# A change to a kernel

A Trainium2 kernel in raw Bass. Each change is traced through the code before it is run; then its result is given, and at the end why.

## The inputs

From the reference program:

~~~python
D_MODEL = 1024
BATCH = 1
SEQ = 512
DEPTH = 2
GRID_W = 64
CTX_LEN = 256
D_MIX = D_MODEL
N_GROUPS_MIX = 4
GROUP_W = D_MIX // N_GROUPS_MIX
D_FF = 4 * D_MODEL
NORM_EPS = 1e-6
GN_EPS = 1e-5
CONV_K = 31
CONV_NORM_GROUPS = 4
RW_HEAD = 64
RW_HEADS = GROUP_W // RW_HEAD
RW_DECAY_LORA = 64
RW_A_LORA = 64
RW_GATE_LORA = 128
RW_LNX_EPS = 64e-5
POOL_WINDOWS = (2, 4, 8, 16)
POOL_CH = GROUP_W // len(POOL_WINDOWS)
MLA_HEADS = 4
MLA_NOPE = 64
MLA_ROPE = 32
MLA_V = 64
MLA_Q_RANK = 256
MLA_KV_RANK = 128
ROPE_BASE = 10000.0
Q_BLOCK = 128
N_CONV_IN = 2 * GROUP_W
N_POOL_IN = GROUP_W
N_Q_IN = MLA_Q_RANK
N_RW_IN = 3 * GROUP_W + RW_GATE_LORA + 2 * RW_DECAY_LORA + 2 * RW_A_LORA
N_KV_IN = MLA_KV_RANK + MLA_ROPE
OFF_POOL = N_CONV_IN
OFF_Q = OFF_POOL + N_POOL_IN
OFF_RW = OFF_Q + N_Q_IN
OFF_KV = OFF_RW + N_RW_IN
P_IN = OFF_KV + N_KV_IN
RW_R = 0
RW_K = GROUP_W
RW_V = 2 * GROUP_W
RW_G = 3 * GROUP_W
RW_W = RW_G + RW_GATE_LORA
RW_A = RW_W + 2 * RW_DECAY_LORA
~~~

The reference program's inputs, by name, type and shape:

~~~text
x: float32 [1, 512, 1024]
c: float32 [1, 1024]
ctx: float32 [1, 256, 1024]
c_ctx: float32 [1024]
ada_w: float32 [2, 1024, 6144]
ada_b: float32 [2, 6144]
norm1_g: float32 [2, 1024]
norm2_g: float32 [2, 1024]
w_in: float32 [2, 1024, 2336]
w_out: float32 [2, 1024, 1024]
conv_dw: float32 [2, 31, 256]
conv_db: float32 [2, 256]
conv_gn_g: float32 [2, 256]
conv_gn_b: float32 [2, 256]
conv_pw: float32 [2, 256, 256]
pool_w: float32 [2, 4, 64, 64]
pool_scale: float32 [2, 256]
rw_mu_prev: float32 [2, 1152]
rw_mu_next: float32 [2, 1152]
rw_w0: float32 [2, 2, 256]
rw_w2: float32 [2, 2, 64, 256]
rw_a0: float32 [2, 2, 256]
rw_a2: float32 [2, 2, 64, 256]
rw_g2: float32 [2, 128, 256]
rw_kk: float32 [2, 256]
rw_ka: float32 [2, 256]
rw_rk: float32 [2, 4, 64]
rw_lnx_g: float32 [2, 256]
rw_lnx_b: float32 [2, 256]
mla_qn_g: float32 [2, 256]
mla_wuq: float32 [2, 256, 384]
mla_kvn_g: float32 [2, 128]
mla_wukv: float32 [2, 128, 512]
mlp_w1: float32 [2, 1024, 4096]
mlp_w2: float32 [2, 4096, 1024]
final_g: float32 [1024]
~~~

## The kernel

This version passes the check below. Parts that the changes do not touch are left out, as marked.

~~~python
from contextlib import ExitStack
import numpy as np
import concourse.bass as bass
from concourse import mybir
F32 = mybir.dt.float32
F32R = mybir.dt.float32r
U32 = mybir.dt.uint32
ALU = mybir.AluOpType
ACT = mybir.ActivationFunctionType
AX_X = mybir.AxisListType.X
P = 128
D = 1024
KT = D // P
CTX, LAT = 256, 512
TOK = CTX + LAT
# ... lines 16 to 18 left out
C = 64
# ... lines 20 to 23 left out
NOPE, ROPE = 64, 32
QD = NOPE + ROPE
# ... lines 26 to 31 stand in the diff
SPL = 2
NORM_EPS, GN_EPS, LNX_EPS = 1e-6, 1e-5, 64e-5
C1 = float(-0.5 * np.exp(-0.5))
SCALE = float(QD) ** -0.5
T = TOK * 4
OFF_POOL, OFF_Q, OFF_RW, OFF_KV = 512, 768, 1024, 2176
IN_UNITS = ([(("q", i), OFF_Q + P * i) for i in range(2)] + [(("kv", 0), OFF_KV), (("rope", 0), OFF_KV + P)]
# ... lines 39 to 44 left out
    at, n = {}, 0
    for name, width in names:
        at[name] = n
# ... lines 48 to 53 left out
VEC_L = columns(VEC)
# ... lines 55 to 63 left out
class Steps:
    def __init__(self):
        self.n = 0
    def up(self):
        self.n += 1
        return 1
class Signal:
    def __init__(self, sem, keys):
        self.sem, self.at = sem, {k: n + 1 for n, k in enumerate(keys)}
class Slots:
    def __init__(self, tensor, full, free):
        self.tensor, self.sem_full, self.sem_free, self.n, self.at = tensor, full, free, 0, {}
    def claim(self, key):
        self.at[key] = self.n
        self.n += 1
        return self.slot(key)
    def slot(self, key):
        return self.tensor[:, self.at[key] % 2, :]
    def reused(self, key):
        return self.at[key] >= 2
    def use(self, key):
        return self.at[key] // 2 + 1
    def full(self, key):
        return self.sem_full[self.at[key] % 2]
    def free(self, key):
        return self.sem_free[self.at[key] % 2]
# ... lines 90 to 104 left out
def rwkv_schedule():
    order = front(0) + [("v", 0)]
    for i in range(4):
        chain, other = scan(i), front(i + 1) if i < 3 else []
        for n, step in enumerate(other):
# ... lines 110 to 114 left out
        if i % 2:
            order.append(("post", i // 2))
        if i == 1:
            order.append(("v", 1))
# ... lines 119 to 125 stand in the diff
        base = (nc.sbuf_base + 31) // 32 * 32
        class Region:
            def __init__(self, offset):
                self.o = offset
            def __call__(self, name, shape, dt=F32):
                size = (int(np.prod(shape[1:])) * 4 + 31) // 32 * 32
                assert self.o + size <= nc.sbuf_usable_end, (name, self.o + size)
                t = nc.alloc_sbuf_tensor_at(name, shape, dt, offset=self.o)
                self.o += size
                return t
        R = Region(base)
        actH, actL, act_at = [], [], []
        for g in range(4):
            act_at.append(R.o)
            actH.append(R(f"act_hi{g}", [P, 2, TOK], F32R))
            actL.append(R(f"act_lo{g}", [P, 2, TOK], F32R))
        raw = R("raw_weights", [P, RAW, KT, P])
        whi = R("weights_hi", [P, SPL, KT, P], F32R)
        wlo = R("weights_lo", [P, SPL, KT, P], F32R)
# ... lines 145 to 151 stand in the diff
        stat = R("softmax_stats", [P, 4, HEADS * TOK // P])
        z_at = R.o
        zt = R("z_tiles", [P, 7, TOK])
        zv = R("z_v", [P, 2, TOK + 2 * C])
        free0 = R.o
# ... lines 157 to 168 stand in the diff
        q_sb = R("q_low_rank", [P, 2, TOK])
        ckv = R("kv_low_rank", [P, TOK])
        krope = R("k_rope", [P, TOK])
        ltmp = R("low_rank_tmp", [P, TOK])
        lrin = R("low_rank_rinv", [P, TOK])
        cs = R("cos_sin", [P, 2, LAT])
# ... lines 175 to 189 stand in the diff
        R = Region(act_at[2])
        acc = R("conv_normed", [P, 2, TOK])
        ptmp = R("pool_tmp", [P, PWID])
        R = Region(free0)
# ... lines 194 to 209 left out
        R = Region(stat_at)
        SP = R("rw_s_decayed", [P, C])
        PC = R("rw_p_end", [P, 2, NC])
        R = Region(act_at[1] + T)
# ... lines 214 to 219 left out
        psB = es.enter_context(nc.psum_tensor("psB", [P, 2, 1024], F32))
        A = Slots(psA, [sem("a0_full"), sem("a1_full")], [sem("a0_free"), sem("a1_free")])
        B = Slots(psB, [sem("b0_full"), sem("b1_full")], [sem("b0_free"), sem("b1_free")])
        V = lambda l, name, i=0, n=1: vec[:, l * VEC_L["end"] + VEC_L[name] + i:][:, 0:n]
        DR = lambda name, i=0, n=1: der[:, DER[name] + i:DER[name] + i + n]
        K = lambda name, n, i=0: cst[:, CST[name] + i:CST[name] + i + n]
        ident, ones, bones = K("ident", P), K("ones", P), K("bones", P)
# ... lines 227 to 229 left out
        PSC = 256
        first = lambda l: 0 if l == 0 else CTX
# ... lines 232 to 238 stand in the diff
        ada_after = lambda l, j: ADA_AFTER.get(j, 0) if l == 0 else 0
        for g in range(GROUPS):
            for j in range(UPG):
                units += [("split", "mlp")] + [("ada", 1)] * ada_after(0, j)
        units += [("split", u[0]) for u in IN_UNITS] + [("split", "out")] * 8
        mlp0[1] = len(units)
        units += [("split", "mlp")] * (UPG * GROUPS)
        split_no, unit_of_split, n = {}, [], 0
        for i, (kind, _) in enumerate(units):
# ... lines 248 to 250 left out
        ada_no = {i: k for k, i in enumerate(i for i, u in enumerate(units) if u[0] == "ada")}
# ... lines 252 to 254 left out
        c_in = sem("constants_in")
        mix_in = sem("mixing_constants_in")
        rw_in = sem("rwkv_constants_in")
        x_in = sem("x_loaded")
        x_kept = sem("x_kept")
        out_done = sem("out_stored")
# ... lines 261 to 266 stand in the diff
        norms = [(l, n) for l in ls for n in (1, 2)] + [(DEPTH, 0)]
        nk = [(n, k) for n in norms for k in range(KT)]
# ... lines 269 to 271 left out
        rms = Signal(sem("rms_ready"), norms)
        mod_ready = Signal(sem("modulated"), nk[:-KT])
        act_hi = Signal(sem("act_hi_ready"), nk[:-KT])
        act_lo = Signal(sem("act_lo_ready"), nk[:-KT])
# ... lines 276 to 331 left out
        def _(pe):
# ... lines 333 to 344 left out
            def linear(n, key, c0, hi=H, lo=L, plus=0, slots=0, each=None):
                dst = A.claim(key)
                if A.reused(key):
# ... lines 348 to 360 stand in the diff
                    if B.reused(("norm", key)):
                        pe.wait_ge(B.free(("norm", key)), B.use(("norm", key)) - 1)
                pe.wait_ge(sq_ready.sem, sq_ready.at[key, k])
                m = span(B.slot(("norm", key)), ones, sq[:, k % 2, :], k == 0, k == KT - 1, c0)
                m.then_inc(sq_used.sem if k < KT - 1 else B.full(("norm", key)), 1)
            def small(pool, key, c0, pairs, part=slice(0, P)):
                dst = pool.claim(key)
                if pool.reused(key):
                    pe.wait_ge(pool.free(key), pool.use(key) - 1)
                for i, (lhsT, rhs) in enumerate(pairs):
# ... lines 371 to 406 stand in the diff
                pe.wait_ge(lr_sq.sem, lr_sq.at[l, 2])
                small(B, (l, "kvstat"), 0, [(ones, kT[:, 0, :])])
# ... lines 409 to 634 left out
                        pe.wait_ge(A.free((l, key, i)), A.use((l, key, i)))
                pe.wait_ge(y_lo.sem, y_lo.at[l, 1])
# ... lines 637 to 676 stand in the diff
            cp = lambda o, i, **k: act.activation(o, i, ACT.Copy, **k)
            def split_hi(n, plus=0, i_plus=0):
                i = unit_of_split[n]
                act.wait_ge(w_in[i % RAW], 16 * (i // RAW + 1) + i_plus)
                act.activation(whi[:, n % SPL], raw[:, i % RAW], ACT.Copy).then_inc(w_hi, 1)
            def ahead(n, key, plus=0, i_plus=0, last=False):
                act.wait_ge(A.full(key), A.use(key) + plus)
# ... lines 684 to 691 left out
            def norm_root(key, c0):
                act.wait_ge(B.full(("norm", key)), B.use(("norm", key)))
                src = B.slot(("norm", key))
                act.activation(rinv[:, c0:], src[:, PSC + c0:], ACT.Sqrt, scale=1.0 / D, bias=NORM_EPS)\
                    .then_inc(rms.sem, 1)
            def operand_hi(key, c0):
                for k in range(KT):
# ... lines 699 to 707 stand in the diff
                for k in range(KT):
                    if l == 0:
                        act.wait_ge(x_in, 16)
                    else:
                        key = (0, "mlp", 0, 8 + k)
# ... lines 713 to 718 stand in the diff
                    act.wait_ge(x_kept, 16)
                nz = 0
                for name, i in (u[0] for u in IN_UNITS):
# ... lines 722 to 734 left out
                    elif name == "z":
                        if nz >= 2:
                            act.wait_ge(z_mixed.sem, z_mixed.at[l, z_order[nz - 2]])
                        cp(wa[:, nz % 2, :], src[:, PSC:])
                        act.activation(z_of(i), src[:, PSC:], ACT.Identity, scale=DR("c0", i)).then_inc(A.free(key), 1)
                        nz += 1
                    elif name == "cg":
                        act.activation(wb[:, i, c0:], src[:, PSC + c0:], ACT.Tanh, scale=0.5).then_inc(A.free(key), 1)
                    elif name == "pool":
# ... lines 744 to 747 left out
                        cp(pp[:, i, PL:PL + LAT], src[:, PSC + CTX:]).then_inc(A.free(key), 1)
# ... lines 749 to 754 left out
                act.activation(ltmp[:, :], src[:, PSC:], ACT.Sqrt, scale=1.0 / P, bias=NORM_EPS).then_inc(lr_rms.sem, 1)
# ... lines 756 to 766 left out
                def softmax(i):
                    e = PSC + (CTX if au[l][i][1] < CTX // P else TOK)
                    act.wait_ge(rowmax.sem, rowmax.at[l, i])
                    act.activation(wa[:, i % 2, 0:e - PSC], psA[:, A.at[(l, "s", i)] % 2, PSC:e], ACT.Exp,
                                           scale=SCALE, bias=stat[:, 1, i:i + 1], accum_out=stat[:, 2, i:i + 1])\
# ... lines 772 to 800 left out
                for i in range(2):
                    act.wait_ge(conv_pre.sem, conv_pre.at[l, i])
                    act.activation(q_sb[:, i, c0:], acc[:, i, c0:], ACT.Tanh).then_inc(conv_th.sem, 1)
# ... lines 804 to 814 left out
                act.activation(zt[:, 5, :], zt[:, 5, :], ACT.Tanh).then_inc(l_lora.sem, 1)
                act.activation(zt[:, 4, c0:], zt[:, 4, c0:], ACT.Tanh, scale=0.5).then_inc(g_th.sem, 1)
                for what, i, *rest in RW:
                    j, d, p = i // 2, i % 2, i % 2
                    un, n_ = (l, j, d), rest[0] if rest else 0
                    if what == "kk":
                        if j:
                            act.wait_ge(prep.sem, prep.at[l, 0, 1])
                        act.activation(nkk[:, :], zt[:, 2 + j, :], ACT.Square, scale=V(l, "kk", j)).then_inc(kk_sq.sem, 1)
# ... lines 824 to 841 left out
                    elif what == "prep" and n_ == 0:
                        act.wait_ge(cum.sem, cum.at[un])
                        act.activation(b[:, 2, :], b[:, 1, :], ACT.Exp, scale=C1).then_inc(exps.sem, 1)
                        act.activation(b3[:, p, :], b[:, 1, :], ACT.Exp, scale=-C1).then_inc(exps.sem, 1)
                    elif what == "prep" and n_ == 1:
                        act.wait_ge(dk.sem, dk.at[un])
                        act.activation(b[:, 0, :], b[:, 0, :], ACT.Exp, scale=C1).then_inc(exps.sem, 1)
# ... lines 849 to 854 left out
                    elif what == "t" and n_:
                        act.wait_ge(A.full((un, "t", n_)), A.use((un, "t", n_)))
                        cp(Tc[:, :, :], chunks(A.slot((un, "t", n_))[:, PSC:])).then_inc(A.free((un, "t", n_)), 1)
# ... lines 858 to 871 left out
                act.wait_ge(A.free((l, "out", KT - 1)), A.use((l, "out", KT - 1)))
# ... lines 873 to 878 stand in the diff
                        done = 8 * (l * GROUPS + g0) + j + 1
                        act.wait_ge(A.full(key), A.use(key) + 8 * g)
                        src = A.slot(key)
                        if j < 8:
                            if j >= 2:
                                act.wait_ge(A.free((l, "mlp", g0, j - 2)), A.use((l, "mlp", g0, j - 2)) + 8 * g)
# ... lines 885 to 907 left out
        def _(dve):
            step = Steps()
            tt, ts, stt = dve.tensor_tensor, dve.tensor_scalar, dve.scalar_tensor_tensor
            def derive(l):
# ... lines 912 to 914 left out
                ts(DR("nkk", 0, 2), V(l, "kk", 0, 2), -1.0, None, ALU.mult)
                ts(DR("s1", 0, 2), V(l, "ka", 0, 2), 0.5, None, ALU.mult)
                ts(DR("s2", 0, 2), V(l, "ka", 0, 2), -0.5, 1.0, ALU.mult, ALU.add)
                ts(DR("hg", 0, 2), V(l, "cgg", 0, 2), 0.5, None, ALU.mult)
# ... lines 919 to 940 stand in the diff
                    tt(tb[:, k % 2, c0:], x[:, k, c0:], rinv[:, c0:], ALU.mult).then_inc(vector_step, step.up())
                    dve.wait_ge(vector_step, step.n)
                    for s_, t0, tn in reversed(segs(c0)):
                        i = ts(hb[:, k % 2, t0:t0 + tn], tb[:, k % 2, t0:t0 + tn], DR(name, 2 * k + s_),
                               mods[:, l, 8 * shift + k, s_:s_ + 1], ALU.mult, ALU.add)
                    i.then_inc(mod_ready.sem, 1)
            def add_gated(l, src, m, gate, c0, key):
                for s_, t0, tn in reversed(segs(c0)):
                    i = stt(x[:, m, t0:t0 + tn], src[:, PSC + t0:PSC + t0 + tn], mods[:, l, 8 * gate + m, s_:s_ + 1],
                            x[:, m, t0:t0 + tn], ALU.mult, ALU.add)
                i.then_inc(A.free(key), 1)
# ... lines 952 to 975 stand in the diff
                        for o, s_, t in ((1, 0, CTX - 1), (CTX + 1, CTX, LAT - 1)):
                            k = stt(z[:, o:o + t], p[:, s_:s_ + t], V(l, "mup", i), z[:, o:o + t], ALU.mult, ALU.add)
                        k.then_inc(vector_step, step.up())
                        nz += 1
# ... lines 980 to 983 left out
                    elif name == "cg":
                        dve.wait_ge(A.free(key), A.use(key))
                        ts(wb[:, i, c0:], wb[:, i, c0:], 0.5, 0.5, ALU.mult, ALU.add).then_inc(vector_step, step.up())
                    elif name == "cv":
# ... lines 988 to 992 left out
                        if l == 0:
                            tt(u_sb[:, i, 15:15 + CTX], src[:, PSC:PSC + CTX], wb[:, i, 0:CTX], ALU.mult)
# ... lines 995 to 1001 stand in the diff
                for i in range(2):
                    q = stt(q_sb[:, i, c0:], q_sb[:, i, c0:], V(l, "qn", i), lrin[:, c0:], ALU.mult, ALU.mult)
                q.then_inc(lr_normed.sem, 1)
                dve.wait_ge(lr_rms.sem, lr_rms.at[l, 1])
                dve.reciprocal(ltmp[:, :], ltmp[:, :]).then_inc(B.free((l, "kvstat")), 1)
                dve.wait_ge(B.free((l, "kvstat")), B.use((l, "kvstat")))
                stt(ckv[:, :], ckv[:, :], V(l, "kvn"), ltmp[:, :], ALU.mult, ALU.mult).then_inc(lr_normed.sem, 1)
                dve.wait_ge(mix_in, 48 * (l + 1))
                def rotate(key, o, signal, skey):
# ... lines 1011 to 1015 left out
                    tt(rtmp[rp, :], src[rp, PSC + CTX:], cs[rp, 1, :], ALU.mult).then_inc(B.free(key), 1)
                    tt(o, o, cs[rp, 0, :], ALU.mult).then_inc(vector_step, step.up())
                    dve.wait_ge(vector_step, step.n)
                    dve.wait_ge(B.free(key), B.use(key))
                    tt(o, o, rtmp[rp, :], ALU.add).then_inc(signal.sem, 1)
# ... lines 1021 to 1026 left out
                def tap(count):
                    for _ in range(count):
# ... lines 1029 to 1043 left out
                        k.then_inc(vector_step, step.up())
# ... lines 1045 to 1048 left out
                def maxima(i):
# ... lines 1050 to 1052 left out
                    dve.tensor_reduce(stat[:, 0, i:i + 1], src[:, PSC:e], AX_X, ALU.max, negate=True)\
                        .then_inc(vector_step, step.up())
                    dve.wait_ge(vector_step, step.n)
                    ts(stat[:, 1, i:i + 1], stat[:, 0, i:i + 1], SCALE, None, ALU.mult).then_inc(rowmax.sem, 1)
                def mixed(i):
                    h, q = au[l][i]
                    dve.wait_ge(A.free((l, "s", i)), A.use((l, "s", i)))
                    dve.reciprocal(stat[:, 3, i:i + 1], stat[:, 2, i:i + 1]).then_inc(vector_step, step.up())
# ... lines 1061 to 1088 left out
                for i in range(2):
# ... lines 1090 to 1094 left out
                    ts(acc[:, i, CTX:], ctap[:, i, o:o + LAT], 1.0, None, ALU.mult).then_inc(conv_sum.sem, 1)
# ... lines 1096 to 1101 left out
                for i in range(2):
                    dve.wait_ge(conv_std.sem, conv_std.at[l, i])
                    dve.reciprocal(q_sb[:, i, c0:], q_sb[:, i, c0:]).then_inc(B.free((l, "cvar", i)), 1)
                    dve.wait_ge(B.free((l, "cvar", i)), B.use((l, "cvar", i)))
                    tt(acc[:, i, c0:], acc[:, i, c0:], q_sb[:, i, c0:], ALU.mult).then_inc(vector_step, step.up())
# ... lines 1107 to 1120 left out
                for what, i, *rest in RW:
# ... lines 1122 to 1126 left out
                    up = lambda i_: K("up" if d == 0 else "lo", C, i_ * C)
# ... lines 1128 to 1150 left out
                    elif what == "prep" and n_ == 2:
# ... lines 1152 to 1155 left out
                        tt(ba, ba, zt[:, 2 + j, :], ALU.mult).then_inc(vector_step, step.up())
# ... lines 1157 to 1200 left out
                    elif what == "t" and n_ == 0:
                        dve.wait_ge(A.free((un, "gram", 2)), A.use((un, "gram", 2)))
                        tt(XT[:, p], LT[:, :, :], m3(up(0)), ALU.mult).then_inc(vector_step, step.up())
                        dve.wait_ge(vector_step, step.n)
                        tt(XT[:, p], XT[:, p], m3(K("istack", C)), ALU.add).then_inc(xt_one.sem, 1)
                        dve.wait_ge(A.full((un, "t", 0)), A.use((un, "t", 0)))
                        src = chunks(A.slot((un, "t", 0))[:, PSC:])
                        tt(X[:, :, :], src, m3(lo(0)), ALU.mult).then_inc(A.free((un, "t", 0)), 1)
                        dve.wait_ge(A.free((un, "t", 0)), A.use((un, "t", 0)))
                        tt(X[:, :, :], X[:, :, :], m3(K("istack", C)), ALU.add).then_inc(x_one.sem, 1)
# ... lines 1211 to 1214 left out
                    elif what == "xt":
                        dve.wait_ge(A.full((un, "xt", n_)), A.use((un, "xt", n_)))
                        src = chunks(A.slot((un, "xt", n_))[:, PSC:])
                        masked_copy(XT[:, p], up(n_), src).then_inc(A.free((un, "xt", n_)), 1)
                    elif what == "w":
                        dve.wait_ge(scan_full.sem, scan_full.at[un, "w", n_])
                        ts(Wc[:, n_ % 2, :], scan_w, 1.0, None, ALU.mult).then_inc(scan_read.sem, 1)
# ... lines 1222 to 1234 left out
                    elif what == "s":
                        dve.wait_ge(y_full.sem, y_full.at[un])
                        src = psB[:, 0, PSC + c0:]
                        if d == 0:
                            if j:
                                dve.wait_ge(y_lo.sem, y_lo.at[l, 0])
                            ts(Y[:, c0:], src, 1.0, None, ALU.mult).then_inc(y_read.sem, 1)
                        else:
                            tt(Y[:, c0:], src, Y[:, c0:], ALU.add).then_inc(y_read.sem, 1)
                    elif what == "post":
# ... lines 1245 to 1256 left out
                        dve.reciprocal(b[:, 2, c0:], b[:, 2, c0:]).then_inc(A.free((l, i, "var")), 1)
                        dve.wait_ge(A.free((l, i, "var")), A.use((l, i, "var")))
                        tt(Y[:, c0:], Y[:, c0:], b[:, 2, c0:], ALU.mult).then_inc(vector_step, step.up())
                        dve.wait_ge(vector_step, step.n)
                        ts(Y[:, c0:], Y[:, c0:], V(l, "lg", i), V(l, "lb", i), ALU.mult, ALU.add)\
                            .then_inc(vector_step, step.up())
                        dve.wait_ge(vector_step, step.n)
                        tt(Y[:, c0:], Y[:, c0:], b3[:, 1, c0:], ALU.add).then_inc(vector_step, step.up())
# ... lines 1265 to 1267 left out
                        tt(Y[:, c0:], src[:, PSC + c0:], Y[:, c0:], ALU.mult).then_inc(A.free((l, i, "gate")), 1)
                dve.wait_ge(x_in, 16 * (l + 2))
                for m in range(KT):
                    key = (l, "out", m)
# ... lines 1272 to 1280 stand in the diff
                        done = 8 * (l * GROUPS + g0) + j + 1
                        if j < 8:
                            dve.wait_ge(relu_ready, done + 8 * g)
                            stt(hsq[:, j % 2, c0:], src[:, PSC + c0:], 0.0, relu[:, j % 2, c0:], ALU.max, ALU.mult)\
# ... lines 1285 to 1288 left out
                        else:
                            add_gated(l, src, j - 8, 5, c0, key)
# ... lines 1291 to 1305 stand in the diff
        @block.gpsimd
        def _(pool):
            step = Steps()
            def split_lo(n, plus=0, i_plus=0):
                i = unit_of_split[n]
                pool.wait_ge(w_hi, n + 1 + plus)
                pool.tensor_tensor(wlo[:, n % SPL], raw[:, i % RAW], f32(whi[:, n % SPL]), ALU.subtract)\
                    .then_inc(w_lo, 1)
            def operand_lo(key, c0):
                for k in range(KT):
                    pool.wait_ge(act_hi.sem, act_hi.at[key, k])
                    pool.tensor_tensor(L(k)[:, c0:], hb[:, k % 2, c0:], f32(H(k))[:, c0:], ALU.subtract)\
                        .then_inc(act_lo.sem, 1)
# ... lines 1319 to 1321 left out
            for l in ls:
                c0 = first(l)
                operand_lo((l, 1), 0)
                pool.wait_ge(act_lo.sem, act_lo.at[(l, 1), KT - 1])
# ... lines 1326 to 1330 left out
                for i in range(N_IN):
                    split_lo(n + SPL)
                    n += 1
                pool.wait_ge(pads.sem, pads.at[(l,)])
                pool.wait_ge(mix_in, 48 * (l + 1))
                for i in range(2):
                    pool.wait_ge(A.free((l, "pool", i)), A.use((l, "pool", i)))
                for i in range(2):
                    cur, buf = pp[:, i, :], ps[:, i, :]
                    pool.tensor_tensor(buf[:, 1:PWID], cur[:, 0:PWID - 1], cur[:, 1:PWID], ALU.add)\
                        .then_inc(pool_step, step.up())
                    widths = ((2, 4), (8, 16))[i]
                    w, src, dst = 2, buf, ptmp[:, :]
                    for part, want in ((slice(0, 64), widths[0]), (slice(64, P), widths[1])):
                        while w < want:
                            h = w // 2
                            pool.wait_ge(pool_step, step.n)
                            pool.tensor_tensor(dst[:, w:PWID - w], src[:, w - h:PWID - w - h], src[:, w + h:PWID - w + h],
                                                    ALU.add).then_inc(pool_step, step.up())
                            src, dst, w = dst, src, 2 * w
                        pool.wait_ge(pool_step, step.n)
                        for s_, t0, tn in segs(c0):
                            o = PL if s_ == 0 else 8
                            pool.tensor_tensor(rcnt[part, i, t0:t0 + tn], src[part, o:o + tn], rcnt[part, i, t0:t0 + tn],
                                                    ALU.mult).then_inc(pool_step, step.up())
# ... lines 1356 to 1410 left out
        def _(sp):
            def load(i, plus_lo=0, plus_ada=0, at=None, plus=0):
                if i >= RAW:
                    before = i - RAW
                    if before in split_no:
                        sp.wait_ge(w_lo, split_no[before] + 1 + plus_lo)
                    else:
# ... lines 1418 to 1429 stand in the diff
                while n < first_in + RAW:
                    load(n)
                    n += 1
                if l == 1:
                    sp.wait_ge(A.free((0, "mlp", 0, 15)), A.use((0, "mlp", 0, 15)) + 8 * (GROUPS - 1))
                    sp.wait_ge(A.free((0, "mlp", 0, 14)), A.use((0, "mlp", 0, 14)) + 8 * (GROUPS - 1))
                    sp.dma_start(kept, x[:, :, CTX:]).then_inc(x_kept, 16)
                sp.wait_ge(act_lo.sem, act_lo.at[(l, 1), KT - 1])
                if l == 1:
                    sp.wait_ge(x_kept, 16)
# ... lines 1440 to 1443 left out
                sp.dma_start(sw_a[:, :], small_a[l]).then_inc(mix_in, 16)
# ... lines 1445 to 1447 left out
                sp.wait_ge(A.free((l, "poolp", 1)), A.use((l, "poolp", 1)))
                sp.dma_start(reset[:, :], big[:, 0:TOK]).then_inc(rw_in, 16)
                sp.dma_start(sw_r[:, :], small_r[l]).then_inc(rw_in, 16)
                sp.wait_ge(y_lo.sem, y_lo.at[l, 1])
                if l == 0:
                    sp.dma_start(x[:, :, :], xT).then_inc(x_in, 16)
                else:
                    sp.dma_start(x[:, :, CTX:], kept).then_inc(x_in, 16)
# ... lines 1456 to 1463 left out
            for k in range(KT):
                sp.wait_ge(fin_ready.sem, fin_ready.at[(k,)])
                sp.dma_start(out[:, k, :], x[:, k, CTX:]).then_inc(out_done, 16)
            sp.wait_ge(out_done, 16 * KT)
def _tables():
# ... lines 1469 to 1474 left out
    for i in range(6):
        h = 1 << i
        lo = (r // (2 * h) == q // (2 * h)) & (r // h % 2 == 1) & (q // h % 2 == 0)
        up = (r // (2 * h) == q // (2 * h)) & (r // h % 2 == 0) & (q // h % 2 == 1)
# ... lines 1479 to 1497 left out
    for i, w in enumerate((2, 4, 8, 16)):
        for t0, n in ((0, CTX), (CTX, LAT)):
            s = np.arange(n)
            cnt = np.clip(s + w - w // 2, 0, n) - np.clip(s - w // 2, 0, n)
            g[64 * (i % 2):64 * (i % 2) + 64, BIG["rcnt"] + TOK * (i // 2) + t0:][:, :n] = 1.0 / cnt.astype(np.float32)
    return c, g
# ... lines 1504 to 1510 stand in the diff
            return tile(a["w_in"][l][:, c:c + P])
        w = np.zeros((D, P), a["w_in"].dtype)
        w[:, NOPE:QD] = a["w_in"][l][:, c:c + ROPE]
        return tile(w)
    def mlp(l, g, j):
# ... lines 1516 to 1527 stand in the diff
                units.append(mlp(l, g, j))
                for _ in range(ADA_AFTER.get(j, 0) if l == 0 else 0):
                    units.append(ada(1, t1))
                    t1 += 1
    stream = np.stack(units)
    vecs = []
    for l in range(DEPTH):
        for name in ("ada_b", "norm1_g", "norm2_g", "conv_dw", "conv_db", "conv_gn_g", "conv_gn_b", "pool_scale",
                     "rw_mu_prev", "rw_mu_next", "rw_w0", "rw_a0", "rw_kk", "rw_ka", "rw_rk", "rw_lnx_g", "rw_lnx_b",
                     "mla_qn_g", "mla_kvn_g"):
# ... lines 1538 to 1544 stand in the diff
        pw = np.zeros((P, 2, P), np.float32)
        for i in range(4):
# ... lines 1547 to 1554 left out
def kernel(**inputs):
    import concourse.bacc as _bacc
    from concourse.bass_utils import run_bass_kernel_spmd as _run
    nc = _bacc.Bacc("TRN2", target_bir_lowering=False, num_devices=1)
# ... lines 1559 to 1566 stand in the diff
~~~

## The check

Each version is built for the chip and then run in the instruction-level simulator with its race detector on. The run must end, and the outputs must be finite and agree with the reference within bounds. A version can fail by a data race, a semaphore race, a deadlock, NaN or inf, wrong values, a read of memory that it has not written, or a refusal by the build. The simulator fills memory that was never written with NaN and refuses most reads of bytes that still belong to an earlier tile.

## Change 1, to the kernel above

~~~diff
--- before.py
+++ after.py
@@ -26,6 +26,7 @@
 FF = 4 * D
 GROUPS = 4
 ADA_AFTER = {1: 2, **{j: 1 for j in range(2, 12)}}
+IN_ADA = [3, 3, 3, 3] + [1] * 9 + [2, 2, 1, 1, 2, 3]
 UPG = 16
 NT_MODS = 48
 RAW = 4
@@ -119,7 +120,7 @@
     return order
 def bc(ap, shape, axis):
     return ap.unsqueeze(axis).to_broadcast(shape)
-def trunk(nc, xT, stream, vecs, cond_in, consts, big, small_a, small_r, kept, out):
+def trunk(nc, xT, stream, vecs, cond_in, consts, big, small_a, small_r, kept, kept_rows, out):
     es = ExitStack()
     with es:
         sem = lambda name: es.enter_context(nc.semaphore(name))
@@ -145,7 +146,6 @@
         cst = R("consts_sb", [P, CST["end"]])
         vec = R("vecs_sb", [P, N_VEC])
         mods = R("mods", [P, DEPTH, NT_MODS, 2])
-        cond = R("cond", [P, KT, 2])
         der = R("derived", [P, DER["end"]])
         sw_r = R("small_r_sb", [P, SW_R["end"]])
         stat_at = R.o
@@ -157,12 +157,14 @@
         x = R("x_tiles", [P, KT, TOK])
         sq = R("squares", [P, 2, TOK])
         rinv = R("rinv", [P, TOK])
+        tb_at = R.o
         tb = R("normed", [P, 2, TOK])
         hb = R("modulated", [P, 2, TOK])
         hid_lo = R("hidden_lo", [P, 8, TOK], F32R)
         relu = R("relu", [P, 2, TOK])
         hsq = R("hidden_sq", [P, 2, TOK])
         hid_hi = Region(z_at)("hidden_hi", [P, 8, TOK], F32R)
+        rows2 = Region(tb_at)("silu_rows2", [P, 2, D])
         R = Region(free0)
         wa = R("work_a", [P, 2, TOK])
         wb = R("work_b", [P, 2, TOK])
@@ -175,15 +177,19 @@
         sw_a = R("small_a_sb", [P, SW_A["end"]])
         UL = 15 + CTX + 15
         u_sb = R("conv_u", [P, 2, UL + LAT + 15])
-        u_acc = R("conv_taps", [P, 2, CTX + 15 + LAT])
         PL = 8 + CTX + 16
         PWID = PL + LAT + 8
         pp = R("pool_p", [P, 2, PWID])
+        rows_at = R.o
+        u_acc = R("conv_taps", [P, 2, CTX + 15 + LAT])
         ps = R("pool_sums", [P, 2, PWID])
         rcnt = R("pool_rcnt", [P, 2, TOK])
         qT = R("q_t", [P, 2, TOK])
         kT = R("k_t", [P, 2, TOK])
         rtmp = R("rope_tmp", [P, LAT])
+        R = Region(rows_at)
+        rows = R("silu_rows", [P, 2, D])
+        rows_tmp = R("silu_rows_tmp", [P, 2, D])
         R = Region(act_at[1])
         v_tok = R("v_tok", [P, TOK // P, HEADS * HD])
         otok = R("o_tok", [P, TOK // P, HEADS * HD])
@@ -232,7 +238,7 @@
         segs = lambda c0: [(0, CTX, LAT)] + ([(1, 0, CTX)] if c0 == 0 else [])
         units = [("ada", 0)] * 16
         for i in range(N_IN):
-            units += [("split", IN_UNITS[i][0])] + [("ada", 0)] * (2 if i < 16 else 0)
+            units += [("split", IN_UNITS[i][0])] + [("ada", 0)] * IN_ADA[i]
         units += [("split", "out")] * 8
         mlp0 = {0: len(units)}
         LOOP = {0: 28, 1: 16}
@@ -261,6 +267,7 @@
         w_in = [sem(f"raw_full{i}") for i in range(RAW)]
         w_hi, w_lo, ada_used = sem("w_hi"), sem("w_lo"), sem("ada_used")
         cond_th, cond_ready = sem("cond_tanh"), sem("cond_ready")
+        rows_kept, rows_in = sem("silu_rows_kept"), sem("silu_rows_in")
         vector_step, pool_step = sem("vector_step"), sem("pool_step")
         relu_ready, hid_hi_ready, hid_ready = sem("relu_ready"), sem("hidden_hi_ready"), sem("hidden_ready")
         ls, hs = range(DEPTH), range(HEADS)
@@ -348,13 +355,6 @@
                     pe.wait_ge(A.free(key), A.use(key) - 1 + slots)
                 pe.wait_ge(w_lo, n + 1 + plus)
                 unit_products(dst, n % SPL, hi, lo, c0, each).then_inc(A.full(key), 1)
-            def modulation(i, dst, plus=0):
-                r = i % RAW
-                pe.wait_ge(w_in[r], 16 * (i // RAW + 1) + plus)
-                for k in range(KT):
-                    m = pe.matmul(dst, raw[:, r, k, :], cond[:, k, :],
-                                  start=k == 0, stop=k == KT - 1)
-                m.then_inc(ada_used, 1)
             def norm_sum(key, k, c0):
                 if k == 0:
                     dst = B.claim(("norm", key))
@@ -371,36 +371,19 @@
                     m = span(dst, lhsT, rhs, i == 0, i == len(pairs) - 1, c0, part)
                 m.then_inc(pool.full(key), 1)
             pe.wait_ge(c_in, 16 * 3)
-            pe.wait_ge(cond_ready, 1)
-            def ada_end(dst, key):
-                pe.matmul(dst[:, 512:514], ident, cond[:, 0, :], start=True, stop=True).then_inc(B.full(key), 1)
-            u = 0
             nsplit = 0
-            dst = B.claim(("ada", 0, 0))
-            if B.reused(("ada", 0, 0)):
-                pe.wait_ge(B.free(("ada", 0, 0)), B.use(("ada", 0, 0)) - 1)
-            for t in range(16):
-                modulation(u, dst[:, 2 * t:2 * t + 2])
-                u += 1
-            ada_end(dst, ("ada", 0, 0))
             for l in ls:
                 c0 = first(l)
+                if l:
+                    pe.wait_ge(ada_used, 2 * NT_MODS)
                 for k in range(KT):
                     norm_sum((l, 1), k, 0)
-                if l == 0:
-                    ada_dst = B.claim(("ada", 0, 1))
-                    if B.reused(("ada", 0, 1)):
-                        pe.wait_ge(B.free(("ada", 0, 1)), B.use(("ada", 0, 1)) - 1)
                 for i, (name, _) in enumerate(IN_UNITS):
                     normed = lambda k: pe.wait_ge(act_lo.sem, act_lo.at[(l, 1), k])
                     linear(nsplit, (l,) + name, c0 if name[0] in LAT_ONLY else 0, each=None if i else normed)
                     nsplit += 1
-                    u += 1
-                    for t in range(2 * i, 2 * i + 2) if l == 0 and i < 16 else ():
-                        modulation(u, ada_dst[:, 2 * t:2 * t + 2])
-                        u += 1
                 if l == 0:
-                    ada_end(ada_dst, ("ada", 0, 1))
+                    pe.wait_ge(ada_used, NT_MODS)
                 pe.wait_ge(mix_in, 48 * (l + 1))
                 pe.wait_ge(lr_sq.sem, lr_sq.at[l, 1])
                 small(B, (l, "qstat"), c0, [(ones, ltmp[:, :]), (ones, lrin[:, :])])
@@ -637,40 +620,29 @@
                 for m_ in range(KT):
                     linear(nsplit, (l, "out", m_), c0)
                     nsplit += 1
-                    u += 1
                     if m_:
                         norm_sum((l, 2), m_ - 1, c0)
                 norm_sum((l, 2), KT - 1, c0)
                 hh, hl = (lambda k: hid_hi[:, k, :]), (lambda k: hid_lo[:, k, :])
-                if l == 0:
-                    adst = B.claim((l, "ada1"))
-                    if B.reused((l, "ada1")):
-                        pe.wait_ge(B.free((l, "ada1")), B.use((l, "ada1")) - 1)
                 def group(g0, g, end=False):
                     normed = lambda k: pe.wait_ge(act_lo.sem, act_lo.at[(l, 2), k])
                     hidden = lambda k: pe.wait_ge(hid_ready, 8 * (l * GROUPS + g0) + k + 1 + 8 * g)
-                    n, i, t = nsplit + UPG * g0, mlp0[l] + LOOP[l] * g0, 0
+                    n = nsplit + UPG * g0
                     for j in range(UPG):
                         linear(n + j, (l, "mlp", g0, j), c0, *((H, L) if j < 8 else (hh, hl)), UPG * g, 8 * g,
                                {0: normed, 8: hidden}.get(j))
                         if end and j > 8:
                             norm_sum((DEPTH, 0), j - 9, CTX)
-                        i += 1
-                        for _ in range(ada_after(l, j)):
-                            modulation(i, adst[:, bass.ds(2 * t + 24 * g, 2)], 16 * (LOOP[l] // RAW) * g)
-                            i, t = i + 1, t + 1
                 if l == 0:
                     with pe.Fori(0, GROUPS) as g:
                         group(0, g)
                     A.n += UPG * (GROUPS - 1)
-                    ada_end(adst, (l, "ada1"))
                 else:
                     with pe.Fori(0, GROUPS - 1) as g:
                         group(0, g)
                     A.n += UPG * (GROUPS - 2)
                     group(GROUPS - 1, 0, True)
                 nsplit += UPG * GROUPS
-                u += LOOP[l] * GROUPS
             norm_sum((DEPTH, 0), KT - 1, CTX)
         @block.scalar
         def _(act):
@@ -699,9 +671,7 @@
                     act.wait_ge(mod_ready.sem, mod_ready.at[key, k])
                     cp(H(k)[:, c0:], hb[:, k % 2, c0:]).then_inc(act_hi.sem, 1)
             act.wait_ge(c_in, 48)
-            act.activation(mods[:, 1, 0:8, :], cond[:, :, :], ACT.Tanh, scale=0.5).then_inc(cond_th, 1)
-            split_hi(0)
-            split_hi(1)
+            act.activation(rows_tmp[:, :, :], rows[:, :, :], ACT.Tanh, scale=0.5).then_inc(cond_th, 1)
             n = 0
             for l in ls:
                 c0 = first(l)
@@ -713,6 +683,9 @@
                         act.wait_ge(A.free(key), A.use(key) + 8 * (GROUPS - 1))
                     square((l, 1), k, 0)
                 norm_root((l, 1), 0)
+                if l == 0:
+                    split_hi(0)
+                    split_hi(1)
                 operand_hi((l, 1), 0)
                 act.wait_ge(der_ready.sem, der_ready.at[(l,)])
                 if l == 1:
@@ -873,6 +846,11 @@
                 square((l, 2), KT - 1, c0)
                 norm_root((l, 2), c0)
                 operand_hi((l, 2), c0)
+                if l == 0:
+                    act.wait_ge(act_lo.sem, act_lo.at[(0, 2), KT - 1])
+                    act.wait_ge(rows_kept, 16)
+                    act.dma_start(rows2[:, :, :].rearrange("p s n -> p (s n)"), kept_rows.to_broadcast([P, 2 * D]))\
+                        .then_inc(rows_in, 16)
                 def group(g0, g, end):
                     for j in range(UPG):
                         key, nj = (l, "mlp", g0, j), n + UPG * g0 + j
@@ -919,22 +897,31 @@
                 ts(DR("hb", 0, 2), V(l, "cgb", 0, 2), 0.5, None, ALU.mult).then_inc(vector_step, step.up())
                 dve.wait_ge(vector_step, step.n)
                 ts(DR("c0", 0, 9), DR("c0", 0, 9), 1.0, None, ALU.add).then_inc(der_ready.sem, 1)
-            def modulations(l, key, t0, t1):
-                dve.wait_ge(B.full(key), B.use(key))
-                src = B.slot(key)[:, 0:2 * (t1 - t0)].rearrange("p (t s) -> p t s", s=2)
-                tt(mods[:, l, t0:t1, :], src, bc(V(l, "ada_b", t0, t1 - t0), [P, t1 - t0, 2], 2), ALU.add)\
-                    .then_inc(B.free(key), 1)
-                dve.wait_ge(B.free(key), B.use(key))
+            def modulate(l, i, silu, junk, t, plus=0, used=0):
+                unit = raw[:, i % RAW].rearrange("p k m -> p (k m)")
+                dve.wait_ge(w_in[i % RAW], 16 * (i // RAW + 1) + plus)
+                if ada_no[i]:
+                    dve.wait_ge(ada_used, ada_no[i] + used)
+                for s_ in range(2):
+                    feature = mods_flat[:, bass.ds(2 * NT_MODS * l + 2 * t + s_, 1)]
+                    k = stt(junk[:, s_, :], unit, 0.5, silu[:, s_, :], ALU.mult, ALU.mult, accum_out=feature)
+                k.then_inc(ada_used, 1)
+            def modulations(l, t0, t1, used):
+                dve.wait_ge(ada_used, used)
+                tt(mods[:, l, t0:t1, :], mods[:, l, t0:t1, :], bc(V(l, "ada_b", t0, t1 - t0), [P, t1 - t0, 2], 2), ALU.add)\
+                    .then_inc(vector_step, step.up())
+                dve.wait_ge(vector_step, step.n)
             def gains(l, name, scale, g):
                 o = DR(name, 0, 16).rearrange("p (t s) -> p t s", s=2)
                 stt(o, mods[:, l, 8 * scale:8 * scale + 8, :], 1.0, bc(V(l, g, 0, 8), [P, 8, 2], 2), ALU.add, ALU.mult)\
                     .then_inc(vector_step, step.up())
                 dve.wait_ge(vector_step, step.n)
-            def norm(key, c0, name, shift):
-                l = key[0]
+            def inverse(key, c0):
                 dve.wait_ge(rms.sem, rms.at[key])
                 dve.reciprocal(rinv[:, c0:], rinv[:, c0:]).then_inc(B.free(("norm", key)), 1)
                 dve.wait_ge(B.free(("norm", key)), B.use(("norm", key)))
+            def norm(key, c0, name, shift):
+                l = key[0]
                 for k in range(KT):
                     if k >= 2:
                         dve.wait_ge(act_lo.sem, act_lo.at[key, k - 2])
@@ -952,24 +939,33 @@
             def masked_copy(o, mask, src):
                 return dve.copy_predicated(o, mask.bitcast(U32).unsqueeze(1).to_broadcast(list(o.shape)), src)
             turned = []
+            mods_flat = mods[:, :, :, :].rearrange("p l t s -> p (l t s)")
             dve.wait_ge(c_in, 48)
             dve.wait_ge(cond_th, 1)
-            stt(mods[:, 1, 8:16, :], mods[:, 1, 0:8, :], 1.0, cond[:, :, :], ALU.add, ALU.mult)\
-                .then_inc(vector_step, step.up())
-            dve.wait_ge(vector_step, step.n)
-            ts(cond[:, :, :], mods[:, 1, 8:16, :], 0.5, None, ALU.mult).then_inc(cond_ready, 1)
+            stt(rows[:, :, :], rows_tmp[:, :, :], 1.0, rows[:, :, :], ALU.add, ALU.mult).then_inc(cond_ready, 1)
+            dve.wait_ge(cond_ready, 1)
             for l in ls:
                 c0 = first(l)
                 derive(l)
                 if l == 0:
-                    modulations(0, ("ada", 0, 0), 0, 16)
+                    for t in range(16):
+                        modulate(0, t, rows, rows_tmp, t)
+                        if t == 7:
+                            inverse((0, 1), 0)
+                    modulations(0, 0, 16, 16)
                 gains(l, "A1", 1, "n1")
+                if l:
+                    inverse((l, 1), 0)
                 norm((l, 1), 0, "A1", 0)
                 if l == 1:
                     dve.wait_ge(x_kept, 16)
-                nz = 0
-                for name, i in (u[0] for u in IN_UNITS):
+                nz, feature, at = 0, 16, 16
+                for n_, (name, i) in enumerate(u[0] for u in IN_UNITS):
                     key = (l, name, i)
+                    at += 1
+                    for _ in range(IN_ADA[n_] if l == 0 else 0):
+                        modulate(0, at, rows, psB, feature)
+                        at, feature = at + 1, feature + 1
                     if name == "z":
                         dve.wait_ge(A.free(key), A.use(key))
                         z, p = z_of(i), wa[:, nz % 2, :]
@@ -995,7 +991,7 @@
                         tt(u_sb[:, i, UL:UL + LAT], src[:, PSC + CTX:], wb[:, i, CTX:], ALU.mult)\
                             .then_inc(A.free(key), 1)
                 if l == 0:
-                    modulations(0, ("ada", 0, 1), 16, 48)
+                    modulations(0, 16, 48, 48)
                 dve.wait_ge(lr_rms.sem, lr_rms.at[l, 0])
                 dve.reciprocal(lrin[:, c0:], lrin[:, c0:]).then_inc(B.free((l, "qstat")), 1)
                 dve.wait_ge(B.free((l, "qstat")), B.use((l, "qstat")))
@@ -1272,9 +1268,17 @@
                     dve.wait_ge(A.full(key), A.use(key))
                     add_gated(l, A.slot(key), m, 2, c0, key)
                 gains(l, "A2", 4, "n2")
+                inverse((l, 2), c0)
                 norm((l, 2), c0, "A2", 3)
+                if l == 0:
+                    dve.wait_ge(rows_in, 16)
                 def group(g0, g):
+                    i, t = mlp0[l] + LOOP[l] * g0, 0
                     for j in range(UPG):
+                        i += 1
+                        for _ in range(ada_after(l, j)):
+                            modulate(1, i, rows2, psB, t + 12 * g, 16 * (LOOP[l] // RAW) * g, 12 * g)
+                            i, t = i + 1, t + 1
                         key = (l, "mlp", g0, j)
                         dve.wait_ge(A.full(key), A.use(key) + 8 * g)
                         src = A.slot(key)
@@ -1291,15 +1295,13 @@
                 if l == 0:
                     with dve.Fori(0, GROUPS) as g:
                         group(0, g)
-                    modulations(1, (0, "ada1"), 0, 48)
+                    modulations(1, 0, 48, 96)
                 else:
                     with dve.Fori(0, GROUPS - 1) as g:
                         group(0, g)
                     group(GROUPS - 1, 0)
             key = (DEPTH, 0)
-            dve.wait_ge(rms.sem, rms.at[key])
-            dve.reciprocal(rinv[:, CTX:], rinv[:, CTX:]).then_inc(B.free(("norm", key)), 1)
-            dve.wait_ge(B.free(("norm", key)), B.use(("norm", key)))
+            inverse(key, CTX)
             for k in range(KT):
                 stt(x[:, k, CTX:], x[:, k, CTX:], vec[:, V_FINAL + k:V_FINAL + k + 1], rinv[:, CTX:],
                                    ALU.mult, ALU.mult).then_inc(fin_ready.sem, 1)
@@ -1418,12 +1420,14 @@
                         sp.wait_ge(ada_used, ada_no[before] + 1 + plus_ada)
                 src = stream[i] if at is None else stream[bass.ds(at, 1)].rearrange("a p n -> (a p) n")
                 sp.dma_start(raw[:, i % RAW], src.rearrange("p (k m) -> p k m", k=KT)).then_inc(w_in[i % RAW], 16)
-            sp.dma_start(cond[:, :, :], cond_in).then_inc(c_in, 16)
+            sp.dma_start(rows[:, :, :].rearrange("p s n -> p (s n)"), cond_in.to_broadcast([P, 2 * D])).then_inc(c_in, 16)
             sp.dma_start(cst[:, :], consts).then_inc(c_in, 16)
             sp.dma_start(vec[:, :], vecs).then_inc(c_in, 16)
+            sp.dma_start(x[:, :, :], xT).then_inc(x_in, 16)
             for i in range(RAW):
                 load(i)
-            sp.dma_start(x[:, :, :], xT).then_inc(x_in, 16)
+            sp.wait_ge(cond_ready, 1)
+            sp.dma_start(kept_rows, rows[0:1, :, :].rearrange("p s n -> p (s n)")).then_inc(rows_kept, 16)
             n = RAW
             for l in ls:
                 first_in = 16 if l == 0 else mlp0[0] + LOOP[0] * GROUPS
@@ -1504,7 +1508,7 @@
 def _layout(a):
     cols = lambda v: np.asarray(v).reshape(-1, P).T
     tile = lambda w: w.reshape(KT, P, P).transpose(1, 0, 2).reshape(P, KT * P)
-    ada = lambda l, t: tile(a["ada_w"][l][:, P * t:P * (t + 1)])
+    ada = lambda l, t: a["ada_w"][l][:, P * t:P * (t + 1)].T
     def projection(l, i):
         (name, _), c = IN_UNITS[i]
         if name != "rope":
@@ -1516,12 +1520,13 @@
         if j < 8:
             return tile(a["mlp_w1"][l][:, D * g + P * j:][:, :P])
         return tile(a["mlp_w2"][l][D * g:D * (g + 1), P * (j - 8):P * (j - 7)])
-    units, t1 = [ada(0, t) for t in range(16)], 0
+    units, t0, t1 = [ada(0, t) for t in range(16)], 16, 0
     for l in range(DEPTH):
         for i in range(N_IN):
             units.append(projection(l, i))
-            if l == 0 and i < 16:
-                units += [ada(0, 16 + 2 * i), ada(0, 17 + 2 * i)]
+            for _ in range(IN_ADA[i] if l == 0 else 0):
+                units.append(ada(0, t0))
+                t0 += 1
         units += [tile(a["w_out"][l][:, P * m:P * (m + 1)]) for m in range(KT)]
         for g in range(GROUPS):
             for j in range(UPG):
@@ -1538,7 +1543,7 @@
             vecs.append(cols(a[name][l]))
     vecs.append(cols(a["final_g"]))
     vecs = np.concatenate(vecs, 1)
-    cond = np.stack([cols(a["c"][0]), cols(a["c_ctx"])], 2)
+    cond = np.concatenate([a["c"][0], a["c_ctx"]])[None]
     rows = lambda w: w.reshape(-1, P, w.shape[-1]).transpose(1, 0, 2).reshape(P, -1)
     sa, sr = [], []
     for l in range(DEPTH):
@@ -1559,8 +1564,9 @@
     arrays = {k: np.ascontiguousarray(v) for k, v in _layout({k: np.asarray(v) for k, v in inputs.items()}).items()}
     args = {k: nc.dram_tensor(k, v.shape, mybir.dt.from_np(v.dtype), kind="ExternalInput").ap() for k, v in arrays.items()}
     kept = nc.dram_tensor("kept", (P, KT, LAT), F32, kind="Internal").ap()
+    kept_rows = nc.dram_tensor("kept_rows", (1, 2 * D), F32, kind="Internal").ap()
     out = nc.dram_tensor("out_t", (P, KT, LAT), F32, kind="ExternalOutput").ap()
-    trunk(nc, kept=kept, out=out, **args)
+    trunk(nc, kept=kept, kept_rows=kept_rows, out=out, **args)
     r = _run(nc, [arrays], core_ids=[0])
     y = r.results[0]["out_t"]
     return y.transpose(2, 1, 0).reshape(1, LAT, D)
~~~

### Trace

1. Hunks in order.
 - `IN_ADA`: 19 counts.
 - `trunk` signature gains `kept_rows`.
 - `cond` is dropped.
 - `rows2` [P,2,D] is laid at `tb_at`.
 - `u_acc` moves behind `pp`; `rows` and `rows_tmp` are laid at `rows_at` over `u_acc`, `ps`, `rcnt`.
 - The unit list uses `IN_ADA`.
 - Semaphores `rows_kept`, `rows_in` are added.
 - PE loses `modulation`, `ada_end` and the B claims for "ada", and gains waits on `ada_used`.
 - ACT takes tanh on rows, runs `split_hi(0)`, `split_hi(1)` later, and issues the `rows2` DMA.
 - DVE gets `modulate` (products with `accum_out` into `mods`), a new `modulations`, and `inverse` split out.
 - SP broadcasts `cond_in`, loads `x` earlier and stores `kept_rows`.
 - The host lays ada tiles transposed and makes `cond` a row.

2. Counts. `IN_ADA` sums to 12 + 9 + 11 = 32 over 19 entries. The inputs give 2336 columns: 18 full units plus the rope unit, 19. So 16 + 32 = 48 features. Positions: input units fill 16..66. Split 18 is at 63, its three ada units at 64, 65, 66, `out` 0 at 67, `out` 1 at 68, and `mlp0[0]` = 75. In DVE, `at` starts at 16, becomes 17 for the first ada unit, and matches. Host order uses the same list.

3. Arithmetic. `rows` becomes (tanh(c/2)+1)·c, and `modulate` multiplies by 0.5 and the transposed weights, summing 1024 products per partition (output feature). That is silu(c)·W. In the MLP loop `t + 12 * g` runs 0..11, then 36..47 at g = 3; `ADA_AFTER` sums to 12; waits add `16 * 7 * g` for `w_in` and `12 * g` for `ada_used`, ending at 96. Consistent.

4. Is `psB` legal and free as junk? Output is fp32 PSUM and both inputs are SBUF starting at partition 0; the Trainium skill's PSUM page allows VectorE 4-byte writes. The B user before is `("norm", (0, 1))`, read by ACT before `rms`; DVE waits `rms` in `inverse`, before any junk write to `psB`. The next user is qstat, behind `pe.wait_ge(ada_used, NT_MODS)`. In the MLP loop `inverse((l, 2), c0)` comes first, and layer 1's norm sum waits for 96. Two modulates into one junk are ordered by `dve.wait_ge(ada_used, ada_no[i] + used)`. Closed.

5. Can the start deadlock? ACT's `split_hi(0)` needs unit 16, whose load needs ada 12 used. DVE stops at t = 7 for `rms`, which ACT signals in `norm_root`, ahead of `split_hi(0)`. `split_hi(1)` needs unit 20, hence split 0's `w_lo`, not DVE's loop. In the middle, with one ada per split, the ada after split n reuses the slot of the ada after split n-2, already used by DVE. At the end, unit 64 reuses 60 (split 17), whose high part waits on an older `A.full`. No cycle appears.

6. `rows2`: `tb` takes 6144 bytes and `hb` follows, so 8192 bytes cover `tb` and part of `hb`. ACT waits `act_lo.at[(0, 2), KT - 1]`, after the last reads of both, and `rows_kept`; DVE waits `rows_in`. The next `tb` write follows `modulations(1, 0, 48, 96)`. Closed.

7. Lifetime of `rows`. From `rows_at`: `u_acc` is 2·783·4 = 6264, padded to 6272; `ps` is 2·800·4 = 6400, spanning 6272..12672; `rcnt` follows to 18816. `rows` is 0..8192 (s=1 at 4096..8192), `rows_tmp` 8192..16384. So `ps[:, 0]` covers 6272..9472, and overlaps row s=1 in 6276..8192 when `buf[:, 1:PWID]` is written. Does anything hold that Pool write behind DVE's last read of `rows`?

8. Pool's printed order is: 19 times `split_lo(n + SPL)`, then waits on `pads`, `mix_in` and `A.free((l, "pool", i))`, then the write. The last `split_lo` is split 20, unit 68; its load waits for unit 64 used. That orders the ada at 64, but not 65 or 66. `A.free` of pool is an ACT evacuation. The printed `mix_in` DMA on SP follows `act_lo` of the norm, not these ada units. DVE meanwhile may still run `modulate(0, 65, rows, psB, 46)` and the one at 66, each reading `silu[:, 1, :]`. The lines that signal `pads` are left out; the change adds no wait to Pool.

9. A second reader of the same bytes is `sp.dma_start(kept_rows, rows[0:1, ...]).then_inc(rows_kept, 16)`. Its completion is waited on in one printed place, ACT's `act.wait_ge(rows_kept, 16)` after norm 2. Pool's write to `ps`, and later DVE's tap writes to `u_acc` (bytes 0..6264, row s=0 and part of s=1), come before it and see no `rows_kept`. SP's later loads wait for other semaphores. The Trainium skill's DMA page says completion is not FIFO per issuing engine and that the ordering available is the completion semaphore, so later `w_in` counts do not prove this read done. This overlap remains even if `pads` orders Pool after DVE.

10. `rcnt` overlaps only `rows_tmp` (12672..16384). Its last use is t = 15, before `norm`, and SP's `act_lo` wait follows that. Step 7's concern therefore stays with `ps` and `u_acc`.

11. Weighing: numerics, PSUM sharing and load order close. The new `rows` storage is reused by `ps` and `u_acc` with no wait on `rows_kept`, and on the printed lines Pool's `ps` write is also unordered with DVE's reads for the last two layer-0 features. Wrong values would need unlucky timing, whereas missing order exists on every schedule. The forecast is a data race, with the unseen `pads` and SP lines as the remaining doubt.

Verdict before the run: it fails with a data race (chance of passing: 14 in 100).

### Result

The version deadlocked.

~~~text
DeadlockException: Deadlock detected!
simulate(): machine quiescent with 73 timeline(s) still parked — deadlock:
  core 0 I-10217: parked on SemWait { wait: SyncWait { sync_type: semaphore, id: 114, ant_name: Some("raw_full0"), wait_mode: sem_ge_imm, wait_value: Some(96), wait_reg: None }, receive_overhead_ns: 8 }
  core 0 I-11580: parked on SemWait { wait: SyncWait { sync_type: semaphore, id: 135, ant_name: Some("act_lo_ready"), wait_mode: sem_ge_imm, wait_value: Some(1), wait_reg: None }, receive_overhead_ns: 7 }
[cut]
~~~

## Trying a fix

The message, cut after two waits, shows `raw_full0` below 96 and `act_lo_ready` below 1. With RAW = 4, 96 on ring slot 0 means unit 20, which ACT's `split_hi(1)` needs. `IN_ADA[0]` = 3 moved split 1 from unit 19 to 20. SP's `while n < first_in + RAW` stops after 19, then awaits `act_lo` of norm 1. That needs `operand_hi`, which ACT runs only after `split_hi(1)`: a cycle. The second wait is DVE's or PE's. SP must load through `unit_of_split[1]` first; delaying `split_hi(1)` instead would likely strand Pool's left-out opening splits. The overlaps of steps 8 and 9 also stand: Pool needs `ada_used` at 48 before writing `ps`, and SP needs `rows_kept` before the `mix_in` loads, whose count Pool and DVE await.

~~~diff
--- before.py
+++ after.py
@@ -1334,4 +1334,5 @@
                     split_lo(n + SPL)
                     n += 1
+                pool.wait_ge(ada_used, NT_MODS)
                 pool.wait_ge(pads.sem, pads.at[(l,)])
                 pool.wait_ge(mix_in, 48 * (l + 1))
@@ -1432,5 +1433,5 @@
             for l in ls:
                 first_in = 16 if l == 0 else mlp0[0] + LOOP[0] * GROUPS
-                while n < first_in + RAW:
+                while n < max(first_in + RAW, unit_of_split[1] + 1):
                     load(n)
                     n += 1
@@ -1440,4 +1441,5 @@
                     sp.dma_start(kept, x[:, :, CTX:]).then_inc(x_kept, 16)
                 sp.wait_ge(act_lo.sem, act_lo.at[(l, 1), KT - 1])
+                sp.wait_ge(rows_kept, 16)
                 if l == 1:
                     sp.wait_ge(x_kept, 16)
~~~

Unit 20 reuses unit 16's slot, so its load needs only `w_lo` at 1, which split 0 supplies without norm 1; layer 1's bound is unchanged. Pool's new wait follows its last input split, and units 64 to 66 load before unit 68, so DVE can reach 48. The doubts are Pool's left-out opening lines, SP's left-out load loop, and a further race or wrong value hidden by the deadlock. Passing looks more likely than not. Chance of passing: 72 in 100.

The patched version passed the check.

The run confirms that the cycle is gone; the patched version was not run on a chip. The loop bound cures it. The two added waits were not tested alone. "SP needs `rows_kept`" is false: a later 128-partition load on SP, once complete, already covers that store. ACT waits for unit 20's load before `operand_hi`, so in layer 0 the store has landed before SP's `act_lo` wait ends, and the added wait holds nothing back. "Without norm 1" is false too: ACT runs `split_hi(0)` behind `norm_root((l, 1), 0)`. Unit 20's load also stands behind the loads of units 17 to 19, which wait for DVE's features 13 to 15. None of these needs norm 1's `act_lo`, so no cycle remains there. The remark on Pool's opening splits guesses at left-out lines.

## Why change 1 failed

The rule comes from the code: a load must not be queued on SP behind a wait that needs the load itself.

Before the change each early split carried two ada units, so split 1 was the last unit that SP's loop issued before its wait.

A second rule decides the overlap of step 8: storage may be written again only behind the last read of its old contents. `pool.wait_ge(ada_used, NT_MODS)` gives that order on any reading of the left-out `pads` lines; no run shows that the race would otherwise have been reported.

A chip would hang as well, because no increment can ever meet the wait; the code settles that.

The trace in hindsight. Step 5 went wrong: "`split_hi(1)` needs unit 20, hence split 0's `w_lo`, not DVE's loop". It had the right unit, but assumed that SP would reach that load. It did not set the load against the end of SP's loop and the wait behind it. Its "not DVE's loop" is wrong too, because SP queues that load behind those of units 17 to 19, which wait for DVE. "No cycle appears" and step 11's claim that load order closes fall with it.

Step 9 is also unsound. The Trainium skill's DMA page says that the increment lands after every earlier write from that SDMA engine, and that a 128-partition tile uses 16 engines. The later stream loads have 128 partitions, so a full `w_in` count on one does cover the earlier `kept_rows` store. The page's warning concerns a later DMA on fewer engines. Step 11 repeats the mistake where it counts the absent wait on `rows_kept` as missing order.

Step 8's overlap, Pool's `ps` write against the reads of `rows` for the last two features, was not reached in the failing run. Whether it is a race without the added wait rests on the left-out `pads` lines.

To carry over. When a change moves units in a prefetched stream, or reorders its consumers, find for each wait of the issuing queue the highest unit that must be loaded before the awaited signal can come, and see that its load stands ahead of that wait.
